# A change to a kernel

A Trainium2 kernel in Tile. Each change is traced through the code before it is run; then its result is given, and at the end why.

## The inputs

From the reference program:

~~~python
D_MODEL = 1024
BATCH = 1
SEQ = 256
DEPTH = 2
HEAD_DIM = 64
MIX_WIDTH = D_MODEL
A_HEADS = 4
DIFF_QK_DIM = HEAD_DIM // 2
DIFF_V_DIM = HEAD_DIM
B_HEADS = 6
C_HEADS = 6
DILATED_PATTERNS = ((128, 1), (512, 4), (2048, 16))
Q_BLOCK = 128
ROPE_THETA = 10000.0
D_FF = 2816
CONV_WIDTH = 3
NORM_EPS = 1e-6
SUBLN_EPS = 1e-5
FORGET_BIAS_INIT = 4.0
A_Q = A_HEADS * 2 * DIFF_QK_DIM
A_K = A_HEADS * 2 * DIFF_QK_DIM
A_V = A_HEADS * DIFF_V_DIM
B_W = B_HEADS * HEAD_DIM
C_W = C_HEADS * HEAD_DIM
IN_COLS = A_Q + A_K + A_V + 3 * B_W + 3 * C_W + C_HEADS
GRID_W = 64
EPS = 1e-6
NA_HEADS = 6
NA_WIN_H = 8
NA_WIN_W = 16
A_WIDTH = NA_HEADS * HEAD_DIM
MLA_HEADS = 6
MLA_Q_RANK = 256
MLA_KV_RANK = 128
MLA_NOPE = 64
MLA_ROPE = 32
MLA_QK = MLA_NOPE + MLA_ROPE
MLA_V = 64
B_WIDTH = MLA_HEADS * MLA_V
CONV_GROUPS = 4
CONV_CH = CONV_GROUPS * HEAD_DIM
CONV_W = 3
C_WIDTH = CONV_CH
D_MIX = A_WIDTH + B_WIDTH + C_WIDTH
IN_COLS_2 = sum(IN_SIZES)
N_EXPERTS = 16
EXPERT_FF = 1024
def setup_inputs(seed=0):
    out = dict(first_inputs(seed))
    for name, value in second_inputs(seed + 1).items():
        if name != "x":
            out[name + "_2"] = value
    return out
def setup_inputs(seed=0):
    import zlib
    import numpy as np
    out = dict(_drawn_inputs(seed))
    spreads = {}
    factors = {'g_attn': 3.952,
     'diff_lambda': 3.565,
     'subln_g': 5.825,
     'g_mlp': 3.276,
     'conv_b': 4.23,
     'q_norm_a_2': 3.117,
     'k_norm_a_2': 3.32,
     'cq_norm_2': 3.652,
     'q_norm_b_2': 3.806,
     'k_norm_b_2': 3.653,
     'b_router_2': 8.0}
    for name, (base, spread) in spreads.items():
        noise = np.random.default_rng([zlib.crc32(name.encode()), seed]).standard_normal(out[name].shape)
        drawn = base * np.exp(spread * noise) if base else spread * noise
        out[name] = jnp.asarray(drawn.astype(out[name].dtype))
    for name, factor in factors.items():
        out[name] = (out[name] * factor).astype(out[name].dtype)
    return out
~~~

## The kernel

This version passes the check below. Parts that the changes do not touch are left out, as marked.

~~~python
import math
from contextlib import ExitStack
import numpy as np
import concourse.bass as bass
import concourse.tile as tile
from concourse import mybir
from concourse._compat import with_exitstack
F32 = mybir.dt.float32
F32R = mybir.dt.float32r
AF = mybir.ActivationFunctionType
ALU = mybir.AluOpType
AX = mybir.AxisListType
D = 1024
T = 256
# ... lines 15 to 17 left out
NE = 16
NEG = -1.0e30
# ... lines 20 to 26 stand in the diff
        self.slot, self.shape, self.dt, self.ops = slot, tuple(shape), dt, ops
    def _with(self, shape, name, *args, **kw):
        return View(self.slot, shape, args[0] if name == "bitcast" else self.dt, self.ops + ((name, args, kw),))
    def __getitem__(self, idx):
        return self._with(np.broadcast_to(np.int8(0), self.shape)[idx].shape, "__getitem__", idx)
    def bitcast(self, dt):
        return self._with(self.shape, "bitcast", dt)
    def to_broadcast(self, shape):
        return self._with(shape, "to_broadcast", list(shape))
    def rearrange(self, pattern, **sizes):
        def parse(side):
            out, group = [], None
            for w in side.replace("(", " ( ").replace(")", " ) ").split():
                if w == "(":
                    group = []
                elif w == ")":
                    out.append(group)
                    group = None
                elif group is None:
                    out.append([w])
                else:
                    group.append(w)
            return out
        left, right = (parse(p) for p in pattern.split("->"))
        size = dict(sizes)
        for names, n in zip(left, self.shape):
            known = math.prod(size[w] for w in names if w in size)
            for w in names:
                if w not in size:
                    size[w] = n // known
        return self._with([math.prod(size[w] for w in g) for g in right], "rearrange", pattern, **sizes)
    def get(self):
        ap = self.slot.get()
        for name, args, kw in self.ops:
            ap = getattr(ap, name)(*args, **kw)
        return ap
class Slot:
# ... lines 64 to 70 stand in the diff
        return self.ap
class Part(Slot):
# ... lines 73 to 78 stand in the diff
class Engine:
    def __init__(self, program, key, real):
        self.program, self.key, self.real = program, key, real
    def __getattr__(self, name):
        call = getattr(self.real, name)
# ... lines 84 to 91 stand in the diff
        self.ops, self.bufs = [], {}
        self.exp_ops, self.silu_ops, self.load = [], [], None
    def tile(self, pool, shape, dt, name, tag, bufs):
        self.bufs[tag] = bufs
        slot = Slot(lambda: pool.tile(list(shape), dt, name=name, tag=tag, bufs=bufs), tag)
        return View(slot, shape, dt)
# ... lines 98 to 162 left out
        elif func in (AF.Exp, AF.Ln):
# ... lines 164 to 166 left out
        op.deps, op.slots = deps, []
# ... lines 168 to 179 left out
    def order(self):
        import bisect
        ops = self.ops
# ... lines 183 to 187 left out
        free = {tag: [0.0] * n for tag, n in self.bufs.items()}
        engines = {e: [] for e in self.LAG}
        clock = {e: 0.0 for e in self.LAG}
        for o in ops:
            if o.left == 0:
                engines[o.engine].append(o.index)
# ... lines 194 to 202 stand in the diff
        while len(out) < len(ops):
            while ops[oldest].start is not None:
                oldest += 1
            best = None
            for e, ready in engines.items():
                found, tried = None, 0
                for i in ready:
# ... lines 210 to 215 left out
                    for s in o.slots:
                        if not s.live:
                            need[s.tag] = need.get(s.tag, 0) + 1
# ... lines 219 to 226 stand in the diff
                    if not ok:
                        continue
# ... lines 229 to 254 left out
            clock[e] = end
            for s in o.slots:
# ... lines 257 to 268 stand in the diff
                if u.left == 0:
                    bisect.insort(engines[u.engine], u.index)
# ... lines 271 to 280 left out
def ring_plan():
    plan = []
    for l in range(DEPTH):
# ... lines 284 to 289 left out
        plan += [("wout", l)]
        for h in range(2):
# ... lines 292 to 310 stand in the diff
def rows(w):
    k, m = w.shape
    return w.reshape(k // 128, 128, m).transpose(1, 0, 2).reshape(128, -1)
def pick(w, cols):
    padded = np.concatenate([w, np.zeros((w.shape[0], 1), w.dtype)], axis=1)
    return padded[:, cols]
def chunk_data(tag, I):
    kind, l = tag[0], tag[1]
# ... lines 319 to 337 left out
    if kind == "down":
        h, i = tag[2], tag[3]
        return blocks(I["w_down"][l][h * 1408:(h + 1) * 1408, i * 512:(i + 1) * 512])
# ... lines 341 to 354 stand in the diff
    return rows(I[{"eg": "w_gate_2", "eu": "w_up_2", "ed": "w_down_2"}[kind]][l, e])
def cols8(v):
# ... lines 357 to 359 left out
def vec1(I, l):
    return np.concatenate([
        cols8(I["g_attn"][l]), cols8(I["g_mlp"][l]),
        *[cols8(I["conv_w"][l, i]) for i in range(3)], cols8(I["conv_b"][l]),
        np.tile(I["subln_g"][l], 2)[:, None], rep(I["forget_bias"][l]),
# ... lines 365 to 377 stand in the diff
    [0, 8, 1, 1, 2, 1, 1, 1, 6, 8, 8, 16, 128]).tolist()
def na_bias(rpb):
# ... lines 380 to 384 left out
    off = kc[None] - c[:, None] + 15
# ... lines 386 to 388 left out
        idx = np.where(inside[:, None, :], ro[None, :, None] * 31 + off[:, None, :], 465)
        out.append(pad[:, idx].transpose(1, 0, 2, 3))
    return np.concatenate(out, axis=0).reshape(128, -1)
# ... lines 392 to 405 left out
    src = p // dim * dim + (p % dim + dim // 2) % dim
# ... lines 407 to 409 left out
def const_main():
    k = np.arange(128)
    tri = (k[:, None] <= k[None]).astype(np.float32)
# ... lines 413 to 422 stand in the diff
    off = diag + 128
    d = np.concatenate([off, diag], axis=1)
# ... lines 425 to 429 left out
    cb, sb = rope_tab(64)
    return np.concatenate([ca, sa, cb, sb, causal, lnc, swap_perm(64)], axis=1)
# ... lines 432 to 447 stand in the diff
        "cv": np.concatenate([cols8(I["c"][0]), cols8(I["g_final"])] + [cols8(I["b_mod"][l]) for l in range(2)], axis=1),
        "dl": np.concatenate([rep(I["diff_lambda"][l]) for l in range(2)], axis=1),
# ... lines 450 to 455 left out
def hybrid_kernel(ctx: ExitStack, tc: tile.TileContext, A, out, taps=None):
    nc = tc.nc
    prog = Program()
    V, S, PE, DMA = (Engine(prog, k, e) for k, e in
                     (("V", nc.vector), ("S", nc.scalar), ("PE", nc.tensor), ("D", nc.sync)))
    ringp = ctx.enter_context(tc.tile_pool(name="ringp", bufs=RING))
    res = ctx.enter_context(tc.tile_pool(name="res", bufs=1))
    wk = ctx.enter_context(tc.tile_pool(name="wk", bufs=6))
    sm = ctx.enter_context(tc.tile_pool(name="sm", bufs=8))
    ps = ctx.enter_context(tc.tile_pool(name="ps", bufs=2, space=bass.MemoryType.PSUM))
    uid = [0]
    def nm(s):
# ... lines 468 to 474 stand in the diff
        return prog.tile(sm, [128, 8], F32, nm("ti"), "ti", 12)[:, :n]
    def one_of(pool, shape, name, dt=F32):
        return prog.tile(pool, shape, dt, nm(name), name, 1)
    def psum(tag, bufs):
        return lambda: prog.tile(ps, [128, 512], F32, nm(tag), tag, bufs)
    acc, tps, sps, ops = psum("acc", 2), psum("tps", 2), psum("sps", 3), psum("ops", 1)
# ... lines 481 to 507 stand in the diff
                DMA.dma_start(taps[name][k], t)
    xT = one_of(res, [128, 8, T], "x")
    x8 = [View(Part(xT, (slice(None), k)), [128, T], F32) for k in range(8)]
# ... lines 511 to 517 stand in the diff
    DMA.dma_start(xT, A["x"].rearrange("p (k t) -> p k t", t=T), writes=x8)
    DMA.dma_start(cm, A["cm"])
    DMA.dma_start(pv, A["pv"])
# ... lines 521 to 534 stand in the diff
        hi = prog.tile(wk, [128, 512], F32R, nm("whi"), "whi", 3)
        lo = prog.tile(wk, [128, 512], F32R, nm("wlo"), "wlo", 3)
# ... lines 537 to 539 left out
    def proj(po, w, nk, xh, xl, m=128):
# ... lines 541 to 550 left out
    def proj_v(w, base, kstride, width, xh, xl, pv):
        per = 512 // width if width <= 256 else 1
        for k0 in range(0, 8, per):
            src = w[:, base + k0 * kstride:base + k0 * kstride + per * width]
            hi, lo = split(src, per * width)
            for k in range(k0, k0 + per):
                s = slice((k - k0) * width, (k - k0 + 1) * width)
                for b in range(2):
                    t = slice(b * 128, (b + 1) * 128)
# ... lines 560 to 566 stand in the diff
            if k % 2:
                V.tensor_mul(sq, t, t)
# ... lines 569 to 589 stand in the diff
    def norm_split(tiles, g, shift):
        pb = rms_bcast(tiles, D)
        xh, xl = hl_pair()
# ... lines 593 to 605 stand in the diff
        S.preload_act_table_set("natural_log_exp_and_others")
    V.memset(sct, 0.0)
# ... lines 608 to 623 left out
        po = acc()
# ... lines 625 to 631 left out
        row = [kb(), kb()]
# ... lines 633 to 644 left out
    def rope(src, cos, sin, perm, scale, n=slice(0, 128)):
        t1, t2 = kb(), kb()
        V.scalar_tensor_tensor(t1, src, scale, cos, op0=ALU.mult, op1=ALU.mult)
        V.scalar_tensor_tensor(t2, src, scale, sin, op0=ALU.mult, op1=ALU.mult)
# ... lines 649 to 656 left out
    def causal_scores(q, k, mask, fneg=None, ftok=None, heads=None):
        sp = [sps(), sps()]
        for b in (1, 0):
            n = 128 * (b + 1)
# ... lines 661 to 671 stand in the diff
        for b in (1, 0):
            for i in range(2):
# ... lines 674 to 687 left out
    def attend(maps, vs, po, off=0):
        parts = []
# ... lines 690 to 698 left out
        for i, (o, t0, t1) in enumerate(parts):
            PE.matmul(po[o, :], vs(0, i), t0, start=True, stop=False)
        for i, (o, t0, t1) in enumerate(parts):
            PE.matmul(po[o, 128:256], vs(1, i), t1[:, :128], start=False, stop=True)
# ... lines 703 to 715 stand in the diff
        S.square(s[:parts], src)
        return s
    def first_layer(l):
        P = p1[l]
        M = mods[l]
        xh, xl = norm_split(x8, gain(l, P_GATT, M[0][:, 8:16]), M[0][:, 0:8])
# ... lines 722 to 744 left out
        def vhead(h):
            return lambda b, i: vt[b][(h + i) // 4][:, ((h + i) % 4) * 64:((h + i) % 4) * 64 + 64]
# ... lines 747 to 750 left out
        for c in range(2):
# ... lines 752 to 764 left out
            S.copy(o, po)
# ... lines 766 to 772 stand in the diff
        v_half(1, w, 0)
# ... lines 774 to 786 left out
        for c in range(3):
            po = full_pair(4, c, 4 + 2 * c, cf[:, C_LNC:C_LNC + 256])
            o = kb()
            S.copy(o, po)
# ... lines 791 to 807 stand in the diff
        V.scalar_tensor_tensor(az, z, -1.0, z, op0=ALU.mult, op1=ALU.min)
# ... lines 809 to 820 stand in the diff
        PE.matmul(fq[:, 6:12], tri, lf[:, 6:12], start=False, stop=True)
        ftok = one_of(sm, [128, 12], "ftok")
# ... lines 823 to 839 left out
        xh, xl = norm_split(x8, gain(l, P_GMLP, M[2][:, 0:8]), M[1][:, 8:16])
# ... lines 841 to 870 left out
        tap(f"mlp{l}", x8)
# ... lines 872 to 882 stand in the diff
                PE.matmul(sp[i][:, b * 256:(b + 1) * 256], q[i][:, b * 128:(b + 1) * 128], k[i],
                          start=True, stop=True)
        nb, s4, r4 = tiny(4), tiny(4), tiny(4)
        P4 = [kb() for _ in range(4)]
        if bias is None:
# ... lines 888 to 896 stand in the diff
                i, b = divmod(n, 2)
                V.tensor_tensor_reduce(P4[n], sp[i][:, b * 256:b * 256 + 256], bias(i, b), 1.0, FMIN,
# ... lines 899 to 902 left out
        po = ops()[:, :256]
# ... lines 904 to 922 left out
    def group_norm(os, n0, n, mh, ml, Q):
        pb = rms_bcast(os, n)
        for c, o in enumerate(os):
            V.scalar_tensor_tensor(o, o, Q[:, Q_ON + n0 + c:Q_ON + n0 + c + 1], pb, op0=ALU.mult, op1=ALU.mult)
# ... lines 927 to 1068 stand in the diff
            S.activation(aff[:, b], aff[:, b], AF.Exp, bias=nmx[:, b:b + 1], accum_out=s2[:, b:b + 1])
# ... lines 1070 to 1099 left out
        hh, hl = hl_pair()
        for b in range(2):
            for g in range(2):
                p = tps()
                for j in range(4):
# ... lines 1105 to 1132 stand in the diff
                    for j in range(4):
# ... lines 1134 to 1188 left out
~~~

## The check

Each version is built for the chip and then run in the instruction-level simulator with its race detector on. The run must end, and the outputs must be finite and agree with the reference within bounds. A version can fail by a data race, a semaphore race, a deadlock, NaN or inf, wrong values, a read of memory that it has not written, or a refusal by the build. The simulator fills memory that was never written with NaN and refuses most reads of bytes that still belong to an earlier tile. Tile gives a tile its slot at its first write; tiles of one tag take their slots in the order in which the code first writes them, while other ready work may be reordered; a deadlock over slots is found when the kernel is built. The race detector takes semaphore waits and drains, with what follows from them, as order. Queue order serves between TensorE's matmuls and transposes, except in the row-tile case below; on another engine it does not order a compute instruction's write after an earlier compute instruction's read, whatever the distance. It also counts as data races, when nothing orders them, two engines on one PSUM bank and 32-partition quadrant, reads included; two matmuls from different row tiles of one tiling mode into one bank and quadrant; and two Pool instructions in which different Q7 cores both read or both write the same 16 partitions, the cores being counted from each operand's start partition. A wait on an engine's compute instruction covers its earlier compute instructions. Most reads of SBUF or PSUM bytes last written under another tensor's name are refused, padding included.

## Change 1, to the kernel above

~~~diff
--- before.py
+++ after.py
@@ -20,7 +20,7 @@
 FMIN = -3.0e38
 EPS = 1e-6
 SUBLN_EPS = 1e-5
-RING = 4
+RING = 8
 PSUM_TAGS = ("acc", "tps", "sps", "ops")
 class View:
     def __init__(self, slot, shape, dt, ops=()):
@@ -64,7 +64,7 @@
     def __init__(self, make, tag):
         self.make, self.tag, self.ap = make, tag, None
         self.writers, self.readers, self.users, self.end = {}, [], 0, 0.0
-        self.live = self.queued = False
+        self.live, self.first, self.last = False, None, None
     def get(self):
         if self.ap is None:
             self.ap = self.make()
@@ -73,6 +73,14 @@
     def __init__(self, whole, index):
         super().__init__(lambda: whole.get()[index], None)
         self.live = True
+class Chunk:
+    def __init__(self, cols, tiles):
+        self.cols, self.tiles = cols, tiles
+    def __getitem__(self, idx):
+        a, b = idx[1].start, idx[1].stop
+        i = max(i for i in range(len(self.tiles)) if self.cols[i] <= a)
+        assert b <= self.cols[i + 1]
+        return self.tiles[i][idx[0], a - self.cols[i]:b - self.cols[i]]
 class Op:
     def __init__(self, **kw):
         self.__dict__.update(kw)
@@ -84,8 +92,7 @@
         return lambda *args, **kw: self.program.record(self.key, call, name, args, kw)
 class Program:
     LAG = {"PE": 230.0, "V": 120.0, "S": 130.0, "D": 2000.0}
-    WINDOW, NEAR, FAR = 4000, 200, 900
-    RESERVE = {"kb": 8}
+    WINDOW = 4000
     IN_ORDER = ("acc", "whi", "wlo", "ring")
     TICK, BUSY = 3413.0, 3060.0
     def __init__(self):
@@ -194,9 +201,14 @@
         queues = {tag: [] for tag in self.IN_ORDER}
         for o in ops:
             for s in o.slots:
-                if s.tag in queues and not s.queued:
-                    s.queued = True
-                    queues[s.tag].append(s)
+                if s.first is None:
+                    s.first = o.index
+                    if s.tag in queues:
+                        queues[s.tag].append(s)
+                s.last = o.index
+        held = {tag: np.zeros(len(ops) + 1, int) for tag in self.bufs}
+        for s in {s for o in ops for s in o.slots if s.tag is not None}:
+            held[s.tag][s.first:s.last + 1] += 1
         heads = dict.fromkeys(queues, 0)
         hot, columns, tick = False, 0.0, 0.0
         oldest, out = 0, []
@@ -219,8 +231,7 @@
                             if s.tag in queues and queues[s.tag][heads[s.tag]] is not s:
                                 ok = False
                     for tag, n in need.items():
-                        keep = self.RESERVE.get(tag, 0) if i > oldest + self.NEAR else 0
-                        if len(free[tag]) < n + keep or (keep and i > oldest + self.FAR):
+                        if len(free[tag]) < n or (i > oldest and held[tag][oldest:i].max() + n > self.bufs[tag]):
                             ok = False
                             break
                         t = max(t, free[tag][n - 1])
@@ -257,12 +268,14 @@
                 if not s.live:
                     s.live = True
                     free[s.tag].pop(0)
+                    held[s.tag][oldest:s.first] += 1
                     if s.tag in queues:
                         heads[s.tag] += 1
                 s.users -= 1
                 s.end = max(s.end, end + o.lag)
                 if s.users == 0 and s.tag is not None:
                     bisect.insort(free[s.tag], s.end)
+                    held[s.tag][oldest:s.last + 1] -= 1
             for u in o.users:
                 u.ready = max(u.ready, end + o.lag if u.deps[o] else t)
                 u.left -= 1
@@ -292,19 +305,20 @@
             plan += [("up", l, h, i) for i in range(3)]
             plan += [("down", l, h, i) for i in range(2)]
     for l in range(DEPTH_2):
-        plan += [("s", l, 0), ("s", l, 1), ("s", l, 2), ("wout2", l)]
+        plan += [("s", l, i) for i in range(5)] + [("wout2", l)]
         for e in range(NE):
             plan += [("eg", l, e), ("eu", l, e), ("ed", l, e)]
     return plan
-def chunk_cols(tag):
+S_COLS = (4096,), (4096,), (3584,), (3840,), (4096, 2048)
+def pieces(tag):
     kind = tag[0]
-    if kind == "up":
-        return (8, 8, 6)[tag[3]] * 1024
+    if kind == "up" and tag[3] == 2:
+        return 4096, 2048
     if kind == "down":
-        return 4 * 1408
+        return 2816, 2816
     if kind == "s":
-        return (8192, 5 * 1024 + 1920, 6 * 1024)[tag[2]]
-    return 8192
+        return S_COLS[tag[2]]
+    return 4096, 4096
 def blocks(w):
     k, m = w.shape
     return w.reshape(k // 128, 128, m // 128, 128).transpose(1, 2, 0, 3).reshape(128, -1)
@@ -341,14 +355,18 @@
     if kind == "s":
         w = I["w_in_2"][l]
         if tag[2] == 0:
-            return blocks(np.concatenate([w[:, 0:768], w[:, 1152:1408]], axis=1))
+            kr = pick(w, [-1] * 64 + list(range(1536, 1568)) + list(range(1552, 1568)) + list(range(1536, 1552)))
+            return blocks(np.concatenate([w[:, 1152:1536], kr], axis=1))
+        if tag[2] == 1:
+            return blocks(np.concatenate([w[:, 384:768], w[:, 0:128]], axis=1))
         if tag[2] == 2:
-            return blocks(w[:, 1568:2336])
-        uq = I["w_uq_2"][l].reshape(2, 128, 6, 96).transpose(1, 2, 0, 3).reshape(128, -1)
-        kv = I["w_ukv_2"][l].reshape(128, 6, 128)
-        kr = pick(w, [-1] * 64 + list(range(1536, 1568)) + [-1] * 32)
-        return np.concatenate([rows(w[:, 768:1152]), blocks(w[:, 1408:1536]), blocks(kr), uq,
-                               kv[:, :, :64].reshape(128, -1), kv[:, :, 64:].reshape(128, -1)], axis=1)
+            uq = I["w_uq_2"][l].reshape(2, 128, 6, 96)[..., list(range(96)) + list(range(80, 96)) + list(range(64, 80))]
+            return np.concatenate([blocks(w[:, 128:384]), uq.transpose(1, 2, 0, 3).reshape(128, -1)], axis=1)
+        if tag[2] == 3:
+            kv = I["w_ukv_2"][l].reshape(128, 6, 128)
+            return np.concatenate([rows(w[:, 768:1152]), kv[:, :, :64].reshape(128, -1),
+                                   kv[:, :, 64:].reshape(128, -1)], axis=1)
+        return blocks(np.concatenate([w[:, 1568:1824], w[:, 2080:2336], w[:, 1824:2080]], axis=1))
     if kind == "wout2":
         return blocks(I["w_out_2"][l])
     e = tag[2]
@@ -365,13 +383,13 @@
         rows(I["w_in"][l][:, 3072:3078])], axis=1)
 P_GATT, P_GMLP, P_CW, P_CB, P_SUB, P_FB, P_FZ, P1 = np.cumsum(
     [0, 8, 8, 66, 22, 1, 6, 48]).tolist()
-def pad128(v):
-    return np.concatenate([v, np.zeros(128 - v.size, v.dtype)])[:, None]
+def swap16(v):
+    return np.concatenate([v, v[80:96], v[64:80]])[:, None]
 def vec2(I, l):
     return np.concatenate([
         cols8(I["norm_mix_2"][l]), np.tile(I["q_norm_a_2"][l], 2)[:, None],
         np.tile(I["k_norm_a_2"][l], 2)[:, None], cols8(I["cq_norm_2"][l]), cols8(I["ckv_norm_2"][l]),
-        pad128(I["q_norm_b_2"][l]), pad128(I["k_norm_b_2"][l]),
+        swap16(I["q_norm_b_2"][l]), swap16(I["k_norm_b_2"][l]),
         *[cols8(I["conv_w_2"][l, i]) for i in range(3)], cols8(I["out_norm_2"][l]),
         cols8(I["norm_ffn_2"][l]), rep(I["b_router_2"][l]), rows(I["w_router_2"][l])], axis=1)
 Q_NM, Q_QA, Q_KA, Q_CQ, Q_CKV, Q_QB, Q_KB, Q_CW, Q_ON, Q_NF, Q_BR, Q_WR, P2 = np.cumsum(
@@ -413,10 +431,11 @@
     blk = (k[:, None] // 64 == k[None] // 64).astype(np.float32)
     return np.concatenate([
         np.eye(128, dtype=np.float32), tri, swap_perm(32), blk,
+        np.tile(np.eye(32, dtype=np.float32), (4, 2)),
         rep(np.arange(1, 33, dtype=np.float32)),
         rep(np.array([EPS, 1.0, 1e-6 * 64, 1e-6 * 96] +
                      [SUBLN_EPS / (1.0 - lam_init(l)) ** 2 for l in range(2)], np.float32))], axis=1)
-M_ID, M_TRI, M_PA, M_BLK, M_IOTA, M_EPS, MC = np.cumsum([0, 128, 128, 128, 128, 32, 6]).tolist()
+M_ID, M_TRI, M_PA, M_BLK, M_FOLD, M_IOTA, M_EPS, MC = np.cumsum([0, 128, 128, 128, 128, 64, 32, 6]).tolist()
 def const_first():
     i = np.arange(128)
     diag = i[:, None] - i[None]
@@ -432,16 +451,18 @@
 C_CA, C_SA, C_CB, C_SB, C_CAU, C_LNC, C_PB, CF = np.cumsum([0, 256, 256, 256, 256, 256, 256, 128]).tolist()
 def const_second():
     c, s = rope_tab(32, True)
-    return np.concatenate([c, s], axis=1)
+    return np.concatenate([np.ones((64, T), np.float32), c[:32], -s[:32]], axis=0)
 def pack(I):
     plan = ring_plan()
-    n = sum(128 * chunk_cols(t) for t in plan)
+    n = sum(128 * sum(pieces(t)) for t in plan)
     ring = np.empty(n, np.float32)
     at = 0
     for t in plan:
-        c = chunk_cols(t) * 128
-        ring[at:at + c].reshape(128, -1)[...] = chunk_data(t, I)
-        at += c
+        data, col = chunk_data(t, I), 0
+        for c in pieces(t):
+            ring[at:at + 128 * c].reshape(128, c)[...] = data[:, col:col + c]
+            at += 128 * c
+            col += c
     x = I["x"][0].T.reshape(8, 128, T).transpose(1, 0, 2).reshape(128, -1)
     out = {
         "ring": ring, "x": x,
@@ -468,7 +489,7 @@
         uid[0] += 1
         return f"{s}_{uid[0]}"
     def kb(dt=F32):
-        return prog.tile(res, [128, 256], dt, nm("kb"), "kb", 29)
+        return prog.tile(res, [128, 256], dt, nm("kb"), "kb", 25)
     def tiny(n):
         if n > 8:
             return prog.tile(sm, [128, 16], F32, nm("tz"), "tz", 3)[:, :n]
@@ -481,27 +502,26 @@
     plan = ring_plan()
     state = {"at": 0, "off": 0}
     ahead = []
-    def prefetch(parts=1):
+    def prefetch():
         tag = plan[state["at"]]
-        ahead.append((tag, fetch(*tag, parts=parts)))
+        ahead.append((tag, fetch(*tag)))
     def chunk(*tag):
         if not ahead:
             prefetch()
         got, t = ahead.pop(0)
         assert got == tag, (got, tag)
         return t
-    def fetch(*tag, parts=1):
-        assert plan[state["at"]] == tag, (plan[state["at"]], tag)
-        n = chunk_cols(tag)
-        o = state["off"]
+    def fetch(*tag):
         state["at"] += 1
-        state["off"] += 128 * n
-        t = prog.tile(ringp, [128, 8192], F32, nm("ring"), "ring", RING)
-        src = A["ring"][o:o + 128 * n].rearrange("(p f) -> p f", p=128)
-        for i in range(parts):
-            c = slice(i * n // parts, (i + 1) * n // parts)
-            DMA.dma_start(t[:, c], src[:, c])
-        return t
+        cols, tiles = [0], []
+        for n in pieces(tag):
+            o = state["off"]
+            state["off"] += 128 * n
+            t = prog.tile(ringp, [128, 4096], F32, nm("ring"), "ring", RING)
+            DMA.dma_start(t[:, :n], A["ring"][o:o + 128 * n].rearrange("(p f) -> p f", p=128))
+            cols.append(cols[-1] + n)
+            tiles.append(t)
+        return Chunk(cols, tiles)
     def tap(name, tiles):
         if taps and name in taps:
             for k, t in enumerate(tiles):
@@ -511,7 +531,7 @@
     cv = one_of(res, [128, 16 + 48 * 2], "cv")
     cm = one_of(res, [128, MC], "cm")
     pv = one_of(res, [128, 2 * (P1 + P2)], "pv")
-    cf = one_of(res, [128, CF], "cst")
+    cf = one_of(res, [128, 2304], "cst")[:, :CF]
     dl = kb()
     DMA.dma_start(cv, A["cv"])
     prefetch()
@@ -521,14 +541,22 @@
     DMA.dma_start(dl, A["dl"])
     prefetch()
     DMA.dma_start(cf, A["cf"])
-    prefetch(parts=2)
+    prefetch()
     ident = cm[:, M_ID:M_ID + 128]
     tri = cm[:, M_TRI:M_TRI + 128]
     one = cm[:, M_EPS + 1:M_EPS + 2]
     ones = one.to_broadcast([128, 128])
     permA = cm[:, M_PA:M_PA + 128]
     blk64 = cm[:, M_BLK:M_BLK + 128]
+    fold = cm[64:128, M_FOLD:M_FOLD + 64]
     iota = cm[:, M_IOTA:M_IOTA + 32]
+    pair6 = one_of(res, [128, 6], "pair6")
+    pick6 = one_of(res, [128, 6], "pick6", F32R)[:38]
+    V.tensor_add(pair6, ident[:, 0:6], ident[:, 6:12])
+    V.tensor_add(pick6, ident[:38, 0:6], ident[:38, 32:38])
+    part = one_of(res, [128, 3], "part", F32R)[:64]
+    for i, n in enumerate((1, 4, 2)):
+        V.tensor_scalar(part[:, i:i + 1], one[:64], n / 32.0, None, op0=ALU.mult)
     def epsc(i, n=128):
         return cm[:n, M_EPS + i:M_EPS + i + 1]
     def split(src, n):
@@ -560,7 +588,7 @@
                     PE.matmul(pv[b], xh[k][:, t], lo[:, s], start=(k == 0), stop=False)
                     PE.matmul(pv[b], xl[k][:, t], hi[:, s], start=False, stop=False)
                     PE.matmul(pv[b], xh[k][:, t], hi[:, s], start=False, stop=(k == 7))
-    def rms_bcast(tiles, n):
+    def sum_squares(tiles, n, rhs=None):
         p = tps()
         for k, t in enumerate(tiles):
             sq = kb()
@@ -569,21 +597,32 @@
             else:
                 S.square(sq, t)
             for b in range(2):
-                PE.matmul(p[:, b:b + 1], sq[:, b * 128:(b + 1) * 128], one,
+                PE.matmul(p[:, b * n:(b + 1) * n], sq[:, b * 128:(b + 1) * 128], one if rhs is None else rhs[:, k],
                           start=(k == 0 and b == 0), stop=(k == len(tiles) - 1), skip_group_check=True)
-        r = tiny(2)
-        S.activation(r, p[:, 0:2], AF.Ln, scale=1.0 / n, bias=epsc(0))
-        u, t = tiny(2), tiny(2)
-        V.tensor_scalar(u, p[:, 0:2], -0.5 / n, -0.5 * EPS, op0=ALU.mult, op1=ALU.add)
+        return p
+    def rsqrt(v, scale, eps):
+        r, u, t = tiny(2), tiny(2), tiny(2)
+        if eps is None:
+            S.activation(r, v, AF.Ln, scale=scale)
+            V.tensor_scalar(u, v, -0.5 * scale, None, op0=ALU.mult)
+        else:
+            S.activation(r, v, AF.Ln, scale=scale, bias=epsc(0))
+            V.tensor_scalar(u, v, -0.5 * scale, -0.5 * eps, op0=ALU.mult, op1=ALU.add)
         S.activation(r, r, AF.Exp, scale=-0.5)
         V.tensor_mul(t, u, r)
         V.tensor_mul(t, t, r)
         V.scalar_tensor_tensor(r, t, 1.5, r, op0=ALU.add, op1=ALU.mult)
-        pb = tps()
+        return r
+    def token_rows(r, m=128):
+        p = tps()
         for b in range(2):
-            PE.matmul(pb[:, b * 128:(b + 1) * 128], r[:, b:b + 1].to_broadcast([128, 128]), ident,
+            PE.matmul(p[:m, b * 128:(b + 1) * 128], r[:, b:b + 1].to_broadcast([128, m]), ident,
                       start=True, stop=True)
-        return pb[:, :256]
+        return p[:m, :256]
+    def rms_token(tiles, n):
+        return rsqrt(sum_squares(tiles, 1)[:, 0:2], 1.0 / n, EPS)
+    def rms_bcast(tiles, n):
+        return token_rows(rms_token(tiles, n))
     def hl_pair():
         t = [prog.tile(res, [128, T], F32R, nm("h"), "h", 16) for _ in range(16)]
         return t[:8], t[8:]
@@ -593,13 +632,9 @@
         for k in range(8):
             t = kb()
             V.scalar_tensor_tensor(t, tiles[k], g[:, k:k + 1], pb, op0=ALU.mult, op1=ALU.mult)
-            if shift is None:
-                S.copy(xh[k], t)
-                V.tensor_sub(xl[k], t, xh[k].bitcast(F32))
-            else:
-                S.activation(xh[k], t, AF.Identity, bias=shift[:, k:k + 1])
-                V.scalar_tensor_tensor(xl[k], t, shift[:, k:k + 1], xh[k].bitcast(F32),
-                                       op0=ALU.add, op1=ALU.subtract)
+            S.activation(xh[k], t, AF.Identity, bias=shift[:, k:k + 1])
+            V.scalar_tensor_tensor(xl[k], t, shift[:, k:k + 1], xh[k].bitcast(F32),
+                                   op0=ALU.add, op1=ALU.subtract)
         return xh, xl
     sct = one_of(res, [128, 8, 32], "sct")
     def log_exp_set():
@@ -661,11 +696,11 @@
             o = 128 * b
             for i in range(2):
                 PE.matmul(sp[i][:, o:o + n], q[i][:, b * 128:(b + 1) * 128], k[i][:, :n],
-                          start=True, stop=fneg is None)
-            if fneg is not None:
-                for i in range(2):
-                    PE.matmul(sp[i][:, o:o + n], ident[0:6, heads + i:heads + i + 1].to_broadcast([6, 128]),
-                              fneg[:, :n], start=False, stop=True)
+                          start=(b == 1), stop=fneg is None, skip_group_check=True)
+        if fneg is not None:
+            for i in range(2):
+                PE.matmul(sp[i][:, :384], pick6[:, heads + i:heads + i + 1].to_broadcast([38, 128]), fneg[:38],
+                          start=False, stop=True, skip_group_check=True)
         pa, pb_, pc = kb(), kb(), kb()
         dst = [(pc[:, 0:128], 0), (pc[:, 128:256], 1), (pa, 2), (pb_, 3)]
         mx, nb, s4, r4 = tiny(4), tiny(4), tiny(4), tiny(4)
@@ -703,13 +738,18 @@
     def split_f32(dst_h, dst_l, src):
         S.copy(dst_h, src)
         V.tensor_sub(dst_l, src, dst_h.bitcast(F32))
-    def rstd_part(sq, mat, epsi, scale_n, parts=128):
-        p = tps()
+    def rstd_part(sq, mat, scale_n, epsi=None, extra=None):
+        p = tps()[:, :256]
         for j, s in enumerate(sq):
-            PE.matmul(p[:parts, :256], mat[:parts, :parts] if mat is not None else one[:parts].to_broadcast([parts, parts]), s[:parts], start=(j == 0), stop=(j == len(sq) - 1))
+            PE.matmul(p, ones if mat is None else mat, s, start=(j == 0), stop=(extra is None and j == len(sq) - 1))
+        if extra is not None:
+            PE.matmul(p, *extra, start=False, stop=True)
         r = kb()
-        S.activation(r[:parts], p[:parts, :256], AF.Ln, scale=scale_n, bias=epsc(epsi, parts))
-        S.activation(r[:parts], r[:parts], AF.Exp, scale=-0.5)
+        if epsi is None:
+            S.activation(r, p, AF.Ln, scale=scale_n)
+        else:
+            S.activation(r, p, AF.Ln, scale=scale_n, bias=epsc(epsi))
+        S.activation(r, r, AF.Exp, scale=-0.5)
         return r
     def square(src, parts=128):
         s = kb()
@@ -766,7 +806,7 @@
             sq = kb()
             V.tensor_mul(sq, o, o)
             g2 = 1.0 - lam_init(l)
-            r = rstd_part([sq], blk64, 4 + l, 1.0 / 64 / g2 ** 2)
+            r = rstd_part([sq], blk64, 1.0 / 64 / g2 ** 2, 4 + l)
             V.scalar_tensor_tensor(o, o, P[:, P_SUB:P_SUB + 1], r, op0=ALU.mult, op1=ALU.mult)
             otf.append(o)
         w = chunk("p", l, 1)
@@ -791,17 +831,19 @@
             otf.append(o)
         qk += [qk_block(w, j, 8 + j) for j in range(2, 8)]
         zps = tps()
-        wf = kb(F32R)[:, :96].rearrange("p (a k) -> p a k", a=2)
-        S.copy(wf[:, 0], P[:, P_FZ:P_FZ + 48])
-        V.tensor_sub(wf[:, 1], P[:, P_FZ:P_FZ + 48], wf[:, 0].bitcast(F32))
-        n = 0
+        wf = kb(F32R)[:, :96].rearrange("p (k a h) -> p k a h", k=8, a=2)
+        wz = P[:, P_FZ:P_FZ + 48].rearrange("p (k h) -> p k h", k=8)
+        S.copy(wf[:, :, 0], wz)
+        V.tensor_sub(wf[:, :, 1], wz, wf[:, :, 0].bitcast(F32))
         for k in range(8):
-            for a, b_ in ((xh, 1), (xl, 0), (xh, 0)):
-                for b in range(2):
-                    PE.matmul(zps[:, b * 6:b * 6 + 6], a[k][:, b * 128:(b + 1) * 128],
-                              wf[:, b_, k * 6:k * 6 + 6], start=(n == 0), stop=(n >= 46),
-                              skip_group_check=True)
-                    n += 1
+            wk12 = wf[:, k].rearrange("p a h -> p (a h)")
+            PE.matmul(zps[:12, :256], wk12, xh[k], start=(k == 0), stop=False, skip_group_check=True)
+            PE.matmul(zps[:6, :256], wk12[:, 0:6], xl[k], start=False, stop=(k == 7), skip_group_check=True)
+        zt = kb()
+        S.copy(zt[:12], zps[:12, :256])
+        zps = tps()
+        for b in range(2):
+            PE.matmul(zps[:, b * 6:b * 6 + 6], zt[:12, b * 128:(b + 1) * 128], pair6[:12], start=True, stop=True)
         z, az, lf = tiny(12), tiny(12), tiny(12)
         V.tensor_add(z.rearrange("p (b h) -> p b h", b=2), zps[:, 0:12].rearrange("p (b h) -> p b h", b=2),
                      P[:, None, P_FB:P_FB + 6].to_broadcast([128, 2, 6]))
@@ -809,12 +851,19 @@
         S.activation(az, az, AF.Exp)
         S.activation(az, az, AF.Ln, bias=1.0)
         V.scalar_tensor_tensor(lf, z, 0.0, az, op0=ALU.min, op1=ALU.subtract)
+        lw = kb()[:, :76].rearrange("p (b h) -> p b h", b=2)
+        V.memset(lw, 0.0)
+        for o in (0, 32):
+            V.tensor_copy(lw[:, :, o:o + 6], lf.rearrange("p (b h) -> p b h", b=2))
         fp = tps()
-        PE.matmul(fp[:6, 0:128], lf[:, 0:6], tri, start=True, stop=True)
-        PE.matmul(fp[:6, 128:256], lf[:, 0:6], ones, start=True, stop=False)
-        PE.matmul(fp[:6, 128:256], lf[:, 6:12], tri, start=False, stop=True)
-        fneg = kb()[:6]
-        S.activation(fneg, fp[:6, 0:256], AF.Copy, scale=-1.0)
+        PE.matmul(fp[:38, 0:128], lw[:, 0], tri, start=True, stop=True)
+        PE.matmul(fp[:38, 128:256], lw[:, 0], ones, start=True, stop=False)
+        PE.matmul(fp[:38, 128:256], lw[:, 1], tri, start=False, stop=True)
+        fneg = prog.tile(wk, [128, 384], F32R, nm("fneg"), "fneg", 1)
+        for o, n in ((0, 128), (128, 256)):
+            S.activation(fneg[:38, o:o + n], fp[:38, 0:n], AF.Copy, scale=-1.0)
+            V.scalar_tensor_tensor(fneg[32:38, o:o + n], fp[32:38, 0:n], -1.0, fneg[32:38, o:o + n].bitcast(F32),
+                                   op0=ALU.mult, op1=ALU.subtract)
         fq = tps()
         PE.matmul(fq[:, 0:6], tri, lf[:, 0:6], start=True, stop=True)
         PE.matmul(fq[:, 6:12], ones, lf[:, 0:6], start=True, stop=False)
@@ -872,11 +921,7 @@
     mod_round(0, 0)
     for l in range(DEPTH):
         first_layer(l)
-    pb = rms_bcast(x8, D)
-    for k in range(8):
-        V.scalar_tensor_tensor(x8[k], x8[k], cv[:, 8 + k:9 + k], pb, op0=ALU.mult, op1=ALU.mult)
-    tap("first", x8)
-    def soft_pair(q, k, v, bias):
+    def soft_pair(q, k, v, bias, rq=None):
         sp = [sps(), sps()]
         for b in range(2):
             for i in range(2):
@@ -888,9 +933,10 @@
             for i in range(2):
                 V.tensor_reduce(nb[:, 2 * i:2 * i + 2], sp[i].rearrange("p (b k) -> p b k", b=2), AX.X, ALU.max,
                                 negate=True)
+            V.tensor_mul(nb, nb, rq)
             for n in range(4):
                 S.activation(P4[n], sp[n // 2][:, (n % 2) * 256:(n % 2) * 256 + 256], AF.Exp,
-                             bias=nb[:, n:n + 1], accum_out=s4[:, n:n + 1])
+                             bias=nb[:, n:n + 1], scale=rq[:, n:n + 1], accum_out=s4[:, n:n + 1])
         else:
             mx = tiny(4)
             for n in range(4):
@@ -927,142 +973,186 @@
             split_f32(mh[n0 + c], ml[n0 + c], o)
     def second_layer(l):
         Q = p2[l]
-        nbt = one_of(res, [128, 4, 384], "cst")
-        DMA.dma_start(nbt, A["nb"][l][:, :1536].rearrange("p (h k) -> p h k", h=4))
-        nb = [[nbt[:, h, 128:384], nbt[:, h, 0:256]] for h in range(4)]
-        for h in range(4, 6):
-            nb.append([kb(), kb()])
-            for b in range(2):
-                o = h * 384 + 128 - 128 * b
-                DMA.dma_start(nb[h][b], A["nb"][l][:, o:o + 256])
-        xh, xl = norm_split(x8, Q[:, Q_NM:Q_NM + 8], None)
-        w = chunk("s", l, 0)
-        def block(j):
+        nbt = one_of(res, [128, 6, 384], "cst")
+        DMA.dma_start(nbt, A["nb"][l].rearrange("p (h k) -> p h k", h=6))
+        nb = [[nbt[:, h, 128:384], nbt[:, h, 0:256]] for h in range(6)]
+        xh, xl = hl_pair()
+        if l == 0:
+            gf = cv[:, 8:16]
+            g, two = tiny(8), one_of(sm, [128, 8, 2], "two")
+            V.tensor_mul(g, gf, Q[:, Q_NM:Q_NM + 8])
+            V.tensor_copy(two[:, :, 0], one.to_broadcast([128, 8]))
+            V.tensor_mul(two[:, :, 1], gf, gf)
+        else:
+            g = Q[:, Q_NM:Q_NM + 8]
+        for k in range(8):
+            S.activation(xh[k], x8[k], AF.Copy, scale=g[:, k:k + 1])
+            V.scalar_tensor_tensor(xl[k], x8[k], g[:, k:k + 1], xh[k].bitcast(F32), op0=ALU.mult, op1=ALU.subtract)
+        ms = tiny(2)
+        if l == 0:
+            p = sum_squares(x8, 2, two)
+            V.tensor_scalar(ms, p[:, 0:4:2], EPS / D, EPS * EPS, op0=ALU.mult, op1=ALU.add)
+            V.scalar_tensor_tensor(ms, p[:, 1:4:2], 1.0 / D, ms, op0=ALU.mult, op1=ALU.add)
+            rfin = rsqrt(p[:, 0:4:2], 1.0 / D, EPS)
+        else:
+            p = sum_squares(x8, 1)
+            V.tensor_scalar(ms, p[:, 0:2], 1.0 / D, EPS, op0=ALU.mult, op1=ALU.add)
+        rt = rsqrt(ms, 1.0, None)
+        pm = token_rows(ms, 64)
+        em = kb(F32R)[:64]
+        S.activation(em, pm, AF.Copy, scale=64 * EPS)
+        V.scalar_tensor_tensor(em[32:64], pm[32:64], 64 * EPS, em[32:64].bitcast(F32), op0=ALU.mult, op1=ALU.subtract)
+        eps_term = [(part[:, i:i + 1].to_broadcast([64, 128]), em) for i in range(3)]
+        rb, rb2 = kb(), kb()
+        pr = token_rows(rt)
+        S.copy(rb, pr)
+        S.square(rb2, pr)
+        if l == 0:
+            pr = token_rows(rfin)
+            for k in range(8):
+                V.scalar_tensor_tensor(x8[k], x8[k], gf[:, k:k + 1], pr, op0=ALU.mult, op1=ALU.mult)
+            tap("first", x8)
+        def block(w, j):
             po = acc()[:, :256]
             proj(po, w[:, j * 1024:(j + 1) * 1024], 8, xh, xl)
             return po
-        qa, ka = [], []
-        for n in range(6):
-            po = block(n)
-            isq = n < 3
-            r = rstd_part([square(po)], blk64, 2 if isq else 0, 1.0 if isq else 1.0 / 64)
-            t = kb()
-            g = Q_QA if isq else Q_KA
-            V.scalar_tensor_tensor(t, po, Q[:, g:g + 1], r, op0=ALU.mult, op1=ALU.mult)
-            (qa if isq else ka).append(t)
+        w = chunk("s", l, 0)
         cq = []
-        for n in range(6, 8):
-            po = block(n)
+        for n in range(2):
+            po = block(w, n)
             t = kb()
             S.copy(t, po)
             cq.append(t)
+        r = rstd_part([square(t) for t in cq], None, 1.0 / 256, extra=eps_term[1])
+        for j in range(2):
+            V.scalar_tensor_tensor(cq[j], cq[j], Q[:, Q_CQ + j:Q_CQ + j + 1], r, op0=ALU.mult, op1=ALU.mult)
+        po = block(w, 2)
+        ckv = kb()
+        r = rstd_part([square(po)], None, 1.0 / 128, extra=eps_term[2])
+        V.scalar_tensor_tensor(ckv, po, Q[:, Q_CKV:Q_CKV + 1], r, op0=ALU.mult, op1=ALU.mult)
+        po = block(w, 3)
+        kr, gq, ksq, krot = kb(), kb(), [kb() for _ in range(2)], kb()
+        DMA.dma_start(gq, A["cs"])
+        V.tensor_mul(kr[64:128], po[64:128], rb[64:128])
+        for t in ksq:
+            S.square(t[64:96], kr[64:96])
+        V.scalar_tensor_tensor(kr[64:128], kr[64:128], Q[64:128, Q_KB:Q_KB + 1], gq[64:128],
+                               op0=ALU.mult, op1=ALU.mult)
+        p = tps()
+        PE.matmul(p[64:128, :256], fold, kr[64:128], start=True, stop=True)
+        S.copy(krot[64:128], p[64:128, :256])
+        V.tensor_scalar(gq, gq, Q[:, Q_QB:Q_QB + 1], None, op0=ALU.mult)
+        V.tensor_scalar(gq[:64], gq[:64], Q[:64, Q_KB:Q_KB + 1], None, op0=ALU.mult)
+        def normed(po, g, isq):
+            r = rstd_part([square(po)], blk64, 1.0 if isq else 1.0 / 64, extra=eps_term[0])
+            t = kb()
+            V.scalar_tensor_tensor(t, po, Q[:, g:g + 1], r, op0=ALU.mult, op1=ALU.mult)
+            return t
         w = chunk("s", l, 1)
-        va = []
+        ka = [normed(block(w, n), Q_KA, False) for n in range(3)]
+        qa = [normed(block(w, 3), Q_QA, True)]
+        w2 = chunk("s", l, 2)
+        qa += [normed(block(w2, n), Q_QA, True) for n in range(2)]
+        w = chunk("s", l, 3)
+        va, vb = [], []
         pv = [acc(), acc()]
         proj_v(w, 0, 384, 384, xh, xl, [pv[0][:, :384], pv[1][:, :384]])
+        t2 = kb()
         for b in range(2):
-            t1, t2 = kb(), kb()
-            S.copy(t1, pv[b][:, :256])
-            V.tensor_copy(t2[:, :128], pv[b][:, 256:384])
-            va.append((t1, t2))
+            t1, c = kb(), slice(b * 128, (b + 1) * 128)
+            S.activation(t1, pv[b][:, :256], AF.Copy, scale=rt[:, b:b + 1])
+            V.tensor_scalar(t2[:, c], pv[b][:, 256:384], rt[:, b:b + 1], None, op0=ALU.mult)
+            va.append((t1, t2[:, c]))
+        t2 = kb()
+        for b in range(2):
+            po = acc()
+            t1, c = kb(), slice(b * 128, (b + 1) * 128)
+            PE.matmul(po[:, :384], ckv[:, c], w[:, 3456:3840], start=True, stop=True)
+            S.copy(t1, po[:, :256])
+            V.tensor_copy(t2[:, c], po[:, 256:384])
+            vb.append((t1, t2[:, c]))
         def vhead(vs, h0):
             return lambda b, i: vs[b][(h0 + i) // 4][:, ((h0 + i) % 4) * 64:((h0 + i) % 4) * 64 + 64]
-        oas = []
+        def mla_pair(c):
+            q, k = [], []
+            ps_ = tps()
+            for i in range(2):
+                h = 2 * c + i
+                po = acc()[:, :256]
+                for j in range(2):
+                    o = 2048 + (h * 2 + j) * 128
+                    PE.matmul(po, w2[:, o:o + 128], cq[j], start=(j == 0), stop=(j == 1))
+                sq, t = square(po[:96], 96), kb()
+                V.tensor_mul(t, po, gq)
+                q.append(t)
+                for b in range(2):
+                    PE.matmul(ps_[:, 2 * i + b:2 * i + b + 1], sq[:96, b * 128:(b + 1) * 128], one[:96],
+                              start=True, stop=True)
+            rq = tiny(4)
+            S.activation(rq, ps_[:, 0:4], AF.Ln, bias=epsc(3))
+            S.activation(rq, rq, AF.Exp, scale=-0.5)
+            for i in range(2):
+                h = 2 * c + i
+                po = acc()[:64, :256]
+                PE.matmul(po, w[:, 3072 + h * 64:3136 + h * 64], ckv, start=True, stop=True)
+                sq, t = ksq[i], kb()
+                S.square(sq[:64], po)
+                r = rstd_part([sq[:96]], one[:96].to_broadcast([96, 128]), 1.0 / 96, 0)
+                V.tensor_mul(t[:64], po, r[:64])
+                V.tensor_mul(t[64:128], krot[64:128], r[64:128])
+                k.append(t)
+            return soft_pair(q, k, vhead(vb, 2 * c), None, rq)
+        oas, obs = [], []
         for c in range(3):
             q = [qa[c][64 * i:64 * i + 64] for i in range(2)]
             k = [ka[c][64 * i:64 * i + 64] for i in range(2)]
             oas.append(soft_pair(q, k, vhead(va, 2 * c), lambda i, b: nb[2 * c + i][b]))
-        r = rstd_part([square(t) for t in cq], None, 0, 1.0 / 256)
-        for j in range(2):
-            V.scalar_tensor_tensor(cq[j], cq[j], Q[:, Q_CQ + j:Q_CQ + j + 1], r, op0=ALU.mult, op1=ALU.mult)
-        po = block(3)
-        ckv = kb()
-        r = rstd_part([square(po)], None, 0, 1.0 / 128)
-        V.scalar_tensor_tensor(ckv, po, Q[:, Q_CKV:Q_CKV + 1], r, op0=ALU.mult, op1=ALU.mult)
-        po = block(4)
-        kr = kb()
-        S.copy(kr[64:96], po[64:96])
-        def mla_norm(src, g, isq):
-            r = rstd_part([square(src, 96)], None, 3 if isq else 0, 1.0 if isq else 1.0 / 96, 96)
-            t = kb()
-            V.scalar_tensor_tensor(t[:96], src, Q[:96, g:g + 1], r[:96], op0=ALU.mult, op1=ALU.mult)
-            t1, t2 = kb(), kb()
-            V.tensor_mul(t1[64:96], t[64:96], rt[0][64:96])
-            V.tensor_mul(t2[64:96], t[64:96], rt[1][64:96])
-            p = tps()
-            PE.matmul(p[64:96, :256], permA[64:96, 64:96], t2[64:96], start=True, stop=True)
-            V.tensor_add(t[64:96], p[64:96, :256], t1[64:96])
-            return t[:96]
-        u0 = 5 * 1024
-        vb = []
-        for b in range(2):
-            po = acc()
-            PE.matmul(po[:, :384], ckv[:, b * 128:(b + 1) * 128], w[:, u0 + 1536:u0 + 1920],
-                      start=True, stop=True)
-            t1, t2 = kb(), kb()
-            S.copy(t1, po[:, :256])
-            V.tensor_copy(t2[:, :128], po[:, 256:384])
-            vb.append((t1, t2))
-        rt = [kb(), kb()]
-        for i in range(2):
-            DMA.dma_start(rt[i], A["cs"][:, i * 256:(i + 1) * 256])
-        obs = []
-        for c in range(3):
-            qb, kbh = [], []
-            for h in (2 * c, 2 * c + 1):
-                po = acc()
-                for j in range(2):
-                    o = u0 + (h * 2 + j) * 96
-                    PE.matmul(po[:96, :256], w[:, o:o + 96], cq[j], start=(j == 0), stop=(j == 1))
-                qb.append(mla_norm(po[:96, :256], Q_QB, True))
-                po = acc()
-                o = u0 + 1152 + h * 64
-                PE.matmul(po[:64, :256], w[:, o:o + 64], ckv, start=True, stop=True)
-                kraw = kb()
-                V.tensor_copy(kraw[:64], po[:64, :256])
-                S.copy(kraw[64:96], kr[64:96])
-                kbh.append(mla_norm(kraw[:96], Q_KB, False))
-            obs.append(soft_pair(qb, kbh, vhead(vb, 2 * c), None))
-        w = chunk("s", l, 2)
+            obs.append(mla_pair(c))
+        w = chunk("s", l, 4)
         hc = []
         for n in range(6):
-            po = block(n)
+            po = block(w, n)
             t = kb()
-            if n < 4:
-                S.copy(t, po)
-                hc.append(t)
-            else:
-                V.tensor_mul(t, po, hc[n - 4])
-                cw = [Q[:, Q_CW + 2 * a + n - 4:Q_CW + 2 * a + n - 3] for a in range(3)]
+            if n < 2:
+                V.tensor_mul(t, po, rb2)
+            elif n < 4:
+                V.tensor_mul(t, po, hc[n - 2])
+                cw = [Q[:, Q_CW + 2 * a + n - 2:Q_CW + 2 * a + n - 1] for a in range(3)]
                 y = kb()
                 S.activation(y, t, AF.Copy, scale=cw[1])
                 V.scalar_tensor_tensor(y[:, 1:], t[:, :255], cw[0], y[:, 1:], op0=ALU.mult, op1=ALU.add)
                 V.scalar_tensor_tensor(y[:, :255], t[:, 1:], cw[2], y[:, :255], op0=ALU.mult, op1=ALU.add)
-                V.tensor_mul(hc[n - 4], hc[n - 2], y)
+                t = y
+            else:
+                V.tensor_mul(t, po, rb)
+                V.tensor_mul(hc[n - 2], hc[n - 2], t)
+            hc.append(t)
+        ocs = hc[2:4]
         mh, ml = hl_pair()
         group_norm(oas, 0, 384, mh, ml, Q)
         group_norm(obs, 3, 384, mh, ml, Q)
-        group_norm(hc[0:2], 6, 256, mh, ml, Q)
+        group_norm(ocs, 6, 256, mh, ml, Q)
         w = chunk("wout2", l)
         for m in range(8):
             po = acc()[:, :256]
             proj(po, w[:, m * 1024:(m + 1) * 1024], 8, mh, ml)
             V.tensor_add(x8[m], po, x8[m])
         tap(f"mix{l}", x8)
-        pb = rms_bcast(x8, D)
         hn = []
         for k in range(8):
             t = kb()
-            V.scalar_tensor_tensor(t, x8[k], Q[:, Q_NF + k:Q_NF + k + 1], pb, op0=ALU.mult, op1=ALU.mult)
+            V.tensor_scalar(t, x8[k], Q[:, Q_NF + k:Q_NF + k + 1], None, op0=ALU.mult)
             hn.append(t)
+        rt = rms_token(x8, D)
         lg = tps()
         for b in range(2):
             for k in range(8):
                 PE.matmul(lg[:, b * 16:b * 16 + 16], hn[k][:, b * 128:(b + 1) * 128],
                           Q[:, Q_WR + 16 * k:Q_WR + 16 * k + 16], start=(k == 0), stop=(k == 7))
         aff, sel = one_of(sm, [128, 2, 16], "aff"), one_of(sm, [128, 2, 16], "sel")
-        V.tensor_add(aff, lg[:, :32].rearrange("p (b e) -> p b e", b=2),
-                     Q[:, None, Q_BR:Q_BR + 16].to_broadcast([128, 2, 16]))
+        for b in range(2):
+            V.scalar_tensor_tensor(aff[:, b], lg[:, b * 16:b * 16 + 16], rt[:, b:b + 1], Q[:, Q_BR:Q_BR + 16],
+                                   op0=ALU.mult, op1=ALU.add)
         nmx, s2, r2 = tiny(2), tiny(2), tiny(2)
         V.tensor_reduce(nmx, aff, AX.X, ALU.max, negate=True)
         for b in range(2):
@@ -1105,28 +1195,28 @@
                     PE.transpose(p[:, j * 128:(j + 1) * 128], hn[g * 4 + j][:, b * 128:(b + 1) * 128], ident)
                 for j in range(2):
                     n, s = b * 4 + g * 2 + j, slice(j * 256, (j + 1) * 256)
-                    split_f32(hh[n], hl[n], p[:, s])
-        xs = []
-        for d in range(8):
-            s = slice(d % 2 * 128, d % 2 * 128 + 128)
-            ts = []
-            for h in range(2):
+                    S.activation(hh[n], p[:, s], AF.Copy, scale=rt[:, b:b + 1])
+                    V.scalar_tensor_tensor(hl[n], p[:, s], rt[:, b:b + 1], hh[n].bitcast(F32),
+                                           op0=ALU.mult, op1=ALU.subtract)
+        xs = [[], []]
+        for h in range(2):
+            for d in range(8):
+                s = slice(d % 2 * 128, d % 2 * 128 + 128)
                 po = acc()
                 for b in range(2):
                     PE.matmul(po[:, :256], hl[b * 4 + d // 2][:, s], OH[b][h], start=(b == 0), stop=False)
                     PE.matmul(po[:, :256], hh[b * 4 + d // 2][:, s], OH[b][h], start=False, stop=(b == 1))
                 t = kb()
-                if h:
+                if d % 2:
                     S.copy(t, po[:, :256])
                 else:
                     V.tensor_copy(t, po[:, :256])
-                ts.append(t)
-            xs.append(ts)
+                xs[h].append(t)
         yj = [sps(), sps(), sps(), ops()]
         for e in range(NE):
             wg = chunk("eg", l, e)
             wu = chunk("eu", l, e)
-            xe = [xs[k][e // 8][:, (e % 8) * 32:(e % 8) * 32 + 32] for k in range(8)]
+            xe = [xs[e // 8][k][:, (e % 8) * 32:(e % 8) * 32 + 32] for k in range(8)]
             gu = acc()
             for h, wx in enumerate((wg, wu)):
                 for k in range(8):
~~~

### Trace

1. Hunks in order.
- `RING` 4→8; the ring tile becomes [128,4096] fp32, one DMA per piece, addressed through `Chunk`.
- `Slot.first/last` and the `held` table replace `RESERVE`.
- `ring_plan`, `pieces`, `chunk_data`, `pack`: five "s" chunks, new columns.
- `swap16`, `M_FOLD`, `cs` as one [128,256] table.
- "kb" 29→25; "cst" 2304 columns; new `fold`, `pair6`, `pick6`, `part`.
- `sum_squares`, `rsqrt`, `token_rows` on "tps" and "ti".
- `causal_scores`: start flags, one 38-row matmul on "sps".
- `rstd_part` gains `extra`.
- `zps`, `zt`, `lw`, tag "fneg".
- `soft_pair` gains `rq`; `second_layer` rewritten; router scaling by `rt`; `xs[h][d]`.

2. SBUF per partition. Ring: 8×16 KiB, before 4×32 KiB. "kb" falls by 4096 B. `CF` = 6×256+128 = 1664 columns, so "cst" grows from 6656 to 9216 B (+2560). "fneg" adds 1536, `cm` 256; `pair6`, `pick6`, `part` pad to 32 each; `two` adds 64. Growth is 4512 B against 4096 freed, net +416 B. The total cannot be formed from the printed lines.

3. Does a slice cross a piece? "down": blocks of 1408, boundary 2816 = two blocks. "up" 2: 4096+2048, boundary on a 1024 multiple. s0 and s1: 512 columns×8 = 4096. s2: 2048 + 6×2×128 = 3584; the last `o` is 2048+11×128 = 3456, ending at 3584. s3: 3072+384+384 = 3840; `w[:, 3456:3840]` is the v part. s4: 4096+2048. The slices of the expert and first-layer chunks are left out; `Chunk` asserts on them.

4. Slot counts. `w2` (s2) and `w` (s3) stay live through `mla_pair`: two of 8 ring slots. The `held` test admits an early op only if the maximum over `oldest:i` plus `n` fits `bufs`, so program order stays feasible if the program-order peak fits. "kb" at the attention loop: `cq` 2, `ckv`, `gq`, `ksq` 2, `krot`, `rb`, `rb2`, `ka` 3, `qa` 3, `va` 3, `vb` 3 = 21, `em` being dead. At c=0, `P4` makes 25 during the score step; `qa[0]` and `ka[0]` die at the score matmuls, before `P4` is written, so the count is 23 plus the temporaries of the left-out tail. In `mla_pair(0)`: 19 + `oas[0]` = 20, plus q 2, k 2 and `r` = 25 at the second key; `sq` died earlier. That fits with nothing spare; q and k die before `P4`. At the experts, `xs[0]` needs 8 beside `hn` (dead after the transposes) and `OH`, whose lines are left out. "tps" (2): `p` is last read by `rsqrt` before `pm` and the two `pr` follow, so it fits. "ti": `g`, `ms`, `rfin`, `rt` and three temporaries stay under 12.

5. `causal_scores` written-bits. The Trainium skill, "PSUM — Partial Sum Buffer", states that a start clears the bits of the whole bank on the quadrants written, and that a later matmul overwrites where the bit is clear. b=1 starts and writes columns 128:384; b=0 writes 0:128 with `start=False` onto cleared bits and overwrites. The `fneg` matmul adds over 0:384. `fneg` holds F[0:128] then F[0:256], matching both blocks. `pick6` selects rows h and 32+h. `lw` is zeroed, with copies at 0:6 and 32:38, so rows 6:32 are zero and rows 32:38 end as −fp − hi, the low part. All 38 rows are written by `S.activation(fneg[:38, ...])`.

6. Does that matmul cross row tiles with the 64-row score matmuls in one bank? Contraction 38 rounds to the 64-row mode at row 0, while `q[1]` plausibly starts at partition 64; the callers are left out. The old 6-row matmul belonged to a different mode. If `q[1]`, `k[1]` sit at 64:128, `sp[1]` gets two writes from row tile 64 and then `PE.matmul(sp[i][:, :384], pick6[...], fneg[:38])` from row tile 0, same mode, same bank, all quadrants. Queue order does not serve there. Evidence for the layout: `full_pair(4, c, 4 + 2 * c, ...)` handles two 64-wide heads per call, blocks are 128 partitions, and the second layer slices `qa[c][64 * i:64 * i + 64]`. Tile tracks the write-after-write on `sp[1]` but gives two TensorE instructions queue order only. The wait for `fneg` orders VectorE before the matmul, not the earlier matmuls: `fneg` is produced once, before all three pairs. The i=0 `fneg` matmul targets another bank and carries no wait on TensorE completion. No printed line closes this.

7. Forget logits. The start at k=0 clears quadrant 0. Rows 0:6 collect hi·xh + hi·xl, rows 6:12 lo·xh. `pair6[:12]` folds rows h and 6+h. The two closing groups each finish in one matmul.

8. `sum_squares(x8, 2, two)`: columns 0,2 hold Σx², columns 1,3 Σgf²x². `ms` = mean(gf²x²) + EPS(mean x² + EPS), which is the second norm's variance divided by rfin², so `rt` is right. `x8` is overwritten after its readers through tracked slots.

9. `eps_term`: the sum over `em` is 32 hi + 32 lo rows, times n/32, giving n×64·EPS·ms. For n=1, 4, 2 this equals 64, 256, 128 × EPS·ms, matching the sums before scaling. The main matmuls have 128 rows, the extra 64, so the modes differ.

10. MLA rope. `kr` rows 64:96 plain, 96:128 swapped; `gq` rows hold cos and −sin. `fold` sums row j and 32+j into both halves; q rows 64:128 dotted with the doubled `krot` give the rotated product. The sign rests on `rope_tab`, left out. `ksq[:64]` is written per pair, 64:96 once. In `V.tensor_mul(t[:64], po, r[:64])` and its neighbour, SBUF inputs share a start partition. The k gain on rows 0:64 is folded into `gq`. `nb`×`rq` with `scale=rq` is consistent for positive `rq`, index 2i+b in both.

11. Convolution: column order A (1568), C (2080), B (1824). `hc[0:2]` = A·rb², times C, convolved, times B·rb. The old code formed B × conv(A·C), so the results agree. `rt` from `rms_token` holds one "ti" slot until the transposes.

12. Weighing. Values, written bits and shapes close. The exact fit of "kb" could deadlock if unseen temporaries exceed 25, and fp32r rules are a smaller build risk. The strongest finding is step 6: the 38-row `fneg` matmul from row tile 0 into `sp[1]`, after 64-row matmuls from the upper row tile, with only queue order between them. It depends on the head layout, which the printed lines suggest but do not show. A PSUM row-tile race in the first layer is the expected first failure.

Verdict before the run: it fails with a data race (chance of passing: 36 in 100).

### Result

The version failed with a data race.

~~~text
PsumBankConflict: PSUM bank conflict (core 0): PE WRITE(sps_398_1522) and the earlier PE WRITE(sps_398_1522) both use PSUM bank 5, partitions 0-31, and nothing orders them: the earlier instruction is PE instruction #671 and engine PE is only synchronized with PE instructions through #663. PSUM collision: two Tensor Engine matmuls from different row tiles (stationary operands at SBUF partitions 64 and 0, tiling mode 64x128) write the same PSUM bank quadrant (partitions 0-127 and 0-127) without ordering. The PE array runs different row tiles of one tiling mode concurrently; on trn2 this is NRT error 1004 (PSUM_COLLISION) at 4 or more fp32 columns per matmul and silently wrong sums at 1-2 columns.
Prior Instruction I-1528 :  PE Matmult out=[dt.float32@sps_398_1522_set:[[512, 128], [1, 128]]] in=[dt.float32@kb_346_1414_set+16384:[[256, 64], [1, 128]], dt.float32@kb_328_1287_set+16384:[[256, 64], [1, 128]]] start_tensor_calc=False stop_tensor_calc=False tile_size=(64, 128) tile_position=(64, 0) 
Current Instruction I-1531 :  PE Matmult out=[dt.float32@sps_398_1522_set:[[512, 128], [1, 384]]] in=[dt.float32r@fneg_362_1489_set:[[384, 38], [1, 384]], dt.float32r@pick6_14_138_set+3:[[6, 38], [0, 128]]] start_tensor_calc=False stop_tensor_calc=True tile_size=(64, 128) tile_position=(0, 0)  update:S[PE_49]+=7
~~~

## Trying a fix

Step 6 found this: I-1528 is a `sp[1]` score matmul at row tile 64, I-1531 the 38-row `fneg` matmul at row tile 0, both mode 64x128, PE synchronized only through #663. The repair gives the bias matmul 70 rows, hence the 128-row mode, keeping high and low parts together.

~~~diff
--- before.py
+++ after.py
@@ -552,7 +552,7 @@
     iota = cm[:, M_IOTA:M_IOTA + 32]
     pair6 = one_of(res, [128, 6], "pair6")
-    pick6 = one_of(res, [128, 6], "pick6", F32R)[:38]
+    pick6 = one_of(res, [128, 6], "pick6", F32R)[:70]
     V.tensor_add(pair6, ident[:, 0:6], ident[:, 6:12])
-    V.tensor_add(pick6, ident[:38, 0:6], ident[:38, 32:38])
+    V.tensor_add(pick6, ident[:70, 0:6], ident[:70, 64:70])
     part = one_of(res, [128, 3], "part", F32R)[:64]
     for i, n in enumerate((1, 4, 2)):
@@ -700,5 +700,5 @@
         if fneg is not None:
             for i in range(2):
-                PE.matmul(sp[i][:, :384], pick6[:, heads + i:heads + i + 1].to_broadcast([38, 128]), fneg[:38],
+                PE.matmul(sp[i][:, :384], pick6[:, heads + i:heads + i + 1].to_broadcast([70, 128]), fneg[:70],
                           start=False, stop=True, skip_group_check=True)
         pa, pb_, pc = kb(), kb(), kb()
@@ -852,16 +852,16 @@
         S.activation(az, az, AF.Ln, bias=1.0)
         V.scalar_tensor_tensor(lf, z, 0.0, az, op0=ALU.min, op1=ALU.subtract)
-        lw = kb()[:, :76].rearrange("p (b h) -> p b h", b=2)
+        lw = kb()[:, :140].rearrange("p (b h) -> p b h", b=2)
         V.memset(lw, 0.0)
-        for o in (0, 32):
+        for o in (0, 64):
             V.tensor_copy(lw[:, :, o:o + 6], lf.rearrange("p (b h) -> p b h", b=2))
         fp = tps()
-        PE.matmul(fp[:38, 0:128], lw[:, 0], tri, start=True, stop=True)
-        PE.matmul(fp[:38, 128:256], lw[:, 0], ones, start=True, stop=False)
-        PE.matmul(fp[:38, 128:256], lw[:, 1], tri, start=False, stop=True)
+        PE.matmul(fp[:70, 0:128], lw[:, 0], tri, start=True, stop=True)
+        PE.matmul(fp[:70, 128:256], lw[:, 0], ones, start=True, stop=False)
+        PE.matmul(fp[:70, 128:256], lw[:, 1], tri, start=False, stop=True)
         fneg = prog.tile(wk, [128, 384], F32R, nm("fneg"), "fneg", 1)
         for o, n in ((0, 128), (128, 256)):
-            S.activation(fneg[:38, o:o + n], fp[:38, 0:n], AF.Copy, scale=-1.0)
-            V.scalar_tensor_tensor(fneg[32:38, o:o + n], fp[32:38, 0:n], -1.0, fneg[32:38, o:o + n].bitcast(F32),
+            S.activation(fneg[:70, o:o + n], fp[:70, 0:n], AF.Copy, scale=-1.0)
+            V.scalar_tensor_tensor(fneg[64:70, o:o + n], fp[64:70, 0:n], -1.0, fneg[64:70, o:o + n].bitcast(F32),
                                    op0=ALU.mult, op1=ALU.subtract)
         fq = tps()
~~~

Seventy contraction rows need the 128-row mode, so the bias matmul and the 64-row scores are no longer different row tiles of one mode. `lw` uses 140 of its 256 columns; rows 6:64 are zero and rows 64:70 carry the low part. No tile grows or is added. The remaining risk is a later fault in the rewritten second layer, which the early stop hid. Chance of passing: 82 in 100.

The patched version passed the check.

The run confirms the cause: with 70 contraction rows the bias matmul into `sp[i]` no longer raises the conflict, and the outputs agree with the reference (the patched version was not run on a chip). The patch cures the fault. It adds no wait and keeps the single 384-column matmul and both parts of `fneg`, giving up only the 64-row mode of that matmul. No other printed place needs mending. The hunks work only together; none was tested alone.

## Why change 1 failed

The rule is in the message and in the Trainium skill, "PSUM — Partial Sum Buffer", which agree: different row tiles of one tiling mode must not write one bank and quadrant without an order. At 4 or more fp32 columns this is error 1004, so a chip would be harmed too.

Before the change a 6-row matmul from partition 0 followed these scores. Its rows likely fell in a smaller tiling mode; no message shows its tile size.

The trace in hindsight. Step 6 decided it, with the real cause.

Step 6 rested on left-out callers for the position of `q[1]` and on a guessed 64-row mode; the message confirms both. Its claim about the old 6-row mode stays unconfirmed. The report names `pick6` offset 3, so `heads + i` is 3, likely the second pair; the first was likely ordered by some wait, and step 6 did not separate the pairs.

The doubt over "kb" at 25 (steps 4 and 12) is settled, since the patched version built and ran with that count. Step 10's sign rested on the left-out `rope_tab`; the patched version leaves those lines alone and its values agree with the reference.

To carry over. When a change alters the row count or start partition of a matmul that writes a PSUM bank and quadrant which other matmuls also write, work out the tiling mode and row tile of each writer. Writers in one mode but different row tiles need the same row tile, another tiling mode for one of them, separate banks or quadrants, or a semaphore order or an explicit drain between them.
